# A change to a kernel

A Trainium2 kernel in Tile. Each change is traced through the code before it is run; then its result is given, and at the end why.

## The inputs

From the reference program:

~~~python
D_MODEL = 1024
BATCH = 1
SEQ = 1024
DEPTH = 1
MEM_LEN = 256
RET_HEADS = 8
RET_DK = 64
RET_DV = 64
RET_CHUNK = 128
RET_WIDTH = RET_HEADS * RET_DV
RET_THETA_BASE = 10000.0
DIFF_HEADS = 4
DIFF_DQK = 64
DIFF_DV = 2 * DIFF_DQK
DIFF_WIDTH = DIFF_HEADS * DIFF_DV
Q_BLOCK = 128
MIX_WIDTH = RET_WIDTH + DIFF_WIDTH
RET_QK_COLS = RET_HEADS * RET_DK
DIFF_QK_COLS = DIFF_HEADS * 2 * DIFF_DQK
IN_SIZES = (RET_QK_COLS, RET_QK_COLS, RET_WIDTH, RET_WIDTH, DIFF_QK_COLS, DIFF_QK_COLS, DIFF_WIDTH)
IN_COLS = 2 * RET_QK_COLS + 2 * RET_WIDTH + 2 * DIFF_QK_COLS + DIFF_WIDTH
XATTN_HEADS = 4
XATTN_DH = D_MODEL // XATTN_HEADS
FFN_HIDDEN = -(-(8 * D_MODEL) // (3 * 256)) * 256
EPS = 1e-6
kernel_name = "hymba_retention_diffattn_memxattn_swiglu"
_drawn_inputs = setup_inputs
def setup_inputs(seed: int = 0) -> dict:
    key = jax.random.key(seed)
    ks = jax.random.split(key, 24)
    f32 = jnp.float32
    def w(k, shape, fan_in):
        return jax.random.normal(k, shape, f32) * (fan_in ** -0.5)
    def gain(k, shape):
        return 1.0 + 0.02 * jax.random.normal(k, shape, f32)
    L = DEPTH
    return {
        "x": jax.random.normal(ks[0], (BATCH, SEQ, D_MODEL), f32),
        "mem": jax.random.normal(ks[1], (BATCH, MEM_LEN, D_MODEL), f32),
        "norm_mix": gain(ks[2], (L, D_MODEL)),
        "w_in": w(ks[3], (L, D_MODEL, IN_COLS), D_MODEL),
        "diff_q_gain": gain(ks[4], (L, DIFF_DQK)),
        "diff_k_gain": gain(ks[5], (L, DIFF_DQK)),
        "diff_lambda": 0.1 * jax.random.normal(ks[6], (L, 4, DIFF_DQK), f32),
        "diff_subln": gain(ks[7], (L, DIFF_DV)),
        "group_scale": gain(ks[8], (L, MIX_WIDTH)),
        "w_out": w(ks[9], (L, MIX_WIDTH, D_MODEL), MIX_WIDTH),
        "norm_x": gain(ks[10], (L, D_MODEL)),
        "norm_mem": gain(ks[11], (L, D_MODEL)),
        "xq": w(ks[12], (L, D_MODEL, D_MODEL), D_MODEL),
        "xkv": w(ks[13], (L, D_MODEL, 2 * D_MODEL), D_MODEL),
        "xq_gain": gain(ks[14], (L, XATTN_DH)),
        "xk_gain": gain(ks[15], (L, XATTN_DH)),
        "xo": w(ks[16], (L, D_MODEL, D_MODEL), D_MODEL),
        "norm_ffn": gain(ks[17], (L, D_MODEL)),
        "w_gate": w(ks[18], (L, D_MODEL, FFN_HIDDEN), D_MODEL),
        "w_up": w(ks[19], (L, D_MODEL, FFN_HIDDEN), D_MODEL),
        "w_down": w(ks[20], (L, FFN_HIDDEN, D_MODEL), FFN_HIDDEN),
    }
def setup_inputs(seed=0):
    import zlib
    import numpy as np
    out = dict(_drawn_inputs(seed))
    spreads = {}
    factors = {'diff_q_gain': 6.183,
     'diff_k_gain': 5.316,
     'diff_subln': 5.216,
     'group_scale': 4.805,
     'norm_x': 8.0,
     'norm_mem': 8.0,
     'xq_gain': 8.0,
     'xk_gain': 8.0,
     'norm_ffn': 13.698}
    for name, (base, spread) in spreads.items():
        noise = np.random.default_rng([zlib.crc32(name.encode()), seed]).standard_normal(out[name].shape)
        drawn = base * np.exp(spread * noise) if base else spread * noise
        out[name] = __import__('jax').numpy.asarray(drawn.astype(out[name].dtype))
    for name, factor in factors.items():
        out[name] = (out[name] * factor).astype(out[name].dtype)
    return out
~~~

## The kernel

This version passes the check below.

~~~python
from contextlib import ExitStack
import numpy as np
import concourse.bacc as bacc
import concourse.bass as bass
import concourse.tile as tile
from concourse import bass_utils, mybir
F32 = mybir.dt.float32
F32R = mybir.dt.float32r
I32 = mybir.dt.int32
AF = mybir.ActivationFunctionType
ALU = mybir.AluOpType
AX = mybir.AxisListType
P = 128
S = 1024
D = 1024
NT = 8
KB = 8
M = 256
HID = 2816
NH = HID // P
EPS = 1e-6
MAGIC = 0x5F3759DF
FFN_CHUNKS = [4, 4, 4, 4, 4, 2]
G_MIX, G_MEM, G_GS, G_SUB, G_DQ, G_DK, G_XQ, G_XK = 0, 8, 16, 24, 25, 26, 27, 29
NG = 31
U_RET, U_DIF, U_OUT, U_KV, U_XQ, U_XO, U_GU, U_DN = 0, 16, 28, 36, 52, 60, 68, 112
NU = 134
NW, NST, NT4, NH1, NH5, LEAD = 11, 3, 6, 12, 8, 4
TC = {}
def body(ctx, tc, a, out):
    nc = tc.nc
    ve, sc, gp, sp = nc.vector, nc.scalar, nc.gpsimd, nc.sync
    class pe:
        @staticmethod
        def matmul(*args, **kw):
            return tc.keep_in_program_order(nc.tensor.matmul(*args, **kw))
        @staticmethod
        def transpose(*args, **kw):
            return tc.keep_in_program_order(nc.tensor.transpose(*args, **kw))
    cp = ctx.enter_context(tc.tile_pool(name="const", bufs=1))
    big = ctx.enter_context(tc.tile_pool(name="big", bufs=2))
    stp = ctx.enter_context(tc.tile_pool(name="stp", bufs=NST))
    up = ctx.enter_context(tc.tile_pool(name="up", bufs=NW))
    kvp = ctx.enter_context(tc.tile_pool(name="kvp", bufs=2))
    tp4 = ctx.enter_context(tc.tile_pool(name="tp4", bufs=NT4))
    sm = ctx.enter_context(tc.tile_pool(name="sm", bufs=2))
    drp = ctx.enter_context(tc.tile_pool(name="drp", bufs=1, space=bass.MemoryType.DRAM))
    ps_mm = ctx.enter_context(tc.tile_pool(name="ps_mm", bufs=2, space=bass.MemoryType.PSUM))
    ps_s = ctx.enter_context(tc.tile_pool(name="ps_s", bufs=2, space=bass.MemoryType.PSUM))
    ps_ms = ctx.enter_context(tc.tile_pool(name="ps_ms", bufs=2, space=bass.MemoryType.PSUM))
    def t4(name, dt=F32):
        return tp4.tile([P, 1024], dt, tag="t4", name=name)
    def kv8(name, dt=F32):
        return kvp.tile([P, 2, 1024], dt, tag="kv", name=name)
    def mm(name):
        return ps_mm.tile([P, 512], F32, tag="mm", name=name)
    def ms(name):
        return ps_ms.tile([P, 512], F32, tag="ms", name=name)
    def s2(name):
        return ps_s.tile([P, 1024], F32, tag="S", name=name)
    def small(n, tag, name):
        return sm.tile([P, n], F32, tag=tag, name=name)
    def bc(ap, n):
        return ap.unsqueeze(2).broadcast_to([ap.shape[0], ap.shape[1], n])
    def low(eng, dst, src, hi):
        eng.tensor_tensor(out=dst, in0=src, in1=hi.bitcast(F32), op=ALU.subtract)
    def raw(name):
        return stp.tile([P, 1024], F32, tag="st", name=name)
    def unit(i, name, eng=None, pool=None, heng=None, stage=raw):
        st = stage(f"st_{name}")
        sp.dma_start(st, a["w"][i])
        hi, lo = ((pool or up).tile([P, 1024], F32R, tag="w", name=f"u{x}_{name}") for x in "hl")
        if heng is None:
            sc.copy(hi, st)
        else:
            heng.tensor_copy(hi, st)
        low(eng or gp, lo, st, hi)
        return hi, lo
    def mm3(ps, pairs, start=True, stop=True):
        n = len(pairs)
        for i, ((lh, ll), (rh, rl)) in enumerate(pairs):
            pe.matmul(ps, lh, rh, start=start and i == 0, stop=False)
            pe.matmul(ps, lh, rl, start=False, stop=False)
            pe.matmul(ps, ll, rh, start=False, stop=stop and i == n - 1)
    def mmf(ps, pairs):
        n = len(pairs)
        for i, (l, r) in enumerate(pairs):
            pe.matmul(ps, l, r, start=i == 0, stop=i == n - 1)
    def rsqrt(ss, n, mean, name):
        xh = small(32, "rs_x", f"rx_{name}")[:, :n]
        y = small(32, "rs_y", f"ry_{name}")[:, :n]
        w = small(32, "rs_w", f"rw_{name}")[:, :n]
        ve.tensor_scalar(out=ss, in0=ss, scalar1=mean, scalar2=EPS, op0=ALU.mult, op1=ALU.add)
        ve.tensor_scalar(out=xh, in0=ss, scalar1=-0.5, scalar2=None, op0=ALU.mult)
        ve.tensor_scalar(out=y.bitcast(I32), in0=ss.bitcast(I32), scalar1=1, scalar2=None,
                         op0=ALU.logical_shift_right)
        ve.tensor_scalar(out=y.bitcast(I32), in0=y.bitcast(I32), scalar1=-1, scalar2=MAGIC,
                         op0=ALU.mult, op1=ALU.add)
        for it in range(3):
            ve.tensor_tensor(out=w, in0=y, in1=y, op=ALU.mult)
            ve.tensor_tensor(out=w, in0=w, in1=xh, op=ALU.mult)
            dst = ss if it == 2 else y
            ve.scalar_tensor_tensor(out=dst, in0=w, scalar=1.5, in1=y, op0=ALU.add, op1=ALU.mult)
    def halves(name):
        return [big.tile([P, KB, 2, 512], F32R, tag="A", name=f"{name}{h}") for h in range(2)]
    def tok(hv, k, t):
        ap = hv[t // 4]
        o = (t % 4) * P
        return ap[:, k, 0, o:o + P], ap[:, k, 1, o:o + P]
    p1 = ExitStack()
    c1 = p1.enter_context(tc.tile_pool(name="c1", bufs=1))
    h1p = p1.enter_context(tc.tile_pool(name="h1p", bufs=NH1))
    h5p = p1.enter_context(tc.tile_pool(name="h5p", bufs=NH5))
    uqp = p1.enter_context(tc.tile_pool(name="uqp", bufs=2))
    t4p = p1.enter_context(tc.tile_pool(name="t4p", bufs=3))
    def h1(name, dt=F32):
        return h1p.tile([P, 256], dt, tag="h1", name=name)
    def t4b(name):
        return t4p.tile([P, 1024], F32, tag="t4b", name=name)
    def h5(name):
        return h5p.tile([P, P], F32, tag="h5", name=name)
    def const(pool, name, shape, eng=gp):
        t = pool.tile(list(shape), F32, tag=name, name=name)
        eng.dma_start(t, a[name])
        return t
    gains = const(cp, "gains", (P, NG), eng=sc)
    xT = halves("xT")
    order = [("d", 0), ("r", 0), ("d", 1), ("r", 1), ("d", 2), ("r", 2), ("d", 3), ("r", 3)]
    def load_group(kind, g):
        if kind == "r":
            return [unit(U_RET + 4 * g + i, f"r{g}_{i}") for i in range(4)]
        return [unit(U_DIF + 3 * g + i, f"d{g}_{i}", pool=uqp if i == 0 else up) for i in range(3)]
    def load_xT(q, j):
        st = raw(f"xs{q}_{j}")
        s3 = st.rearrange("p (k t) -> p k t", k=4)
        sp.dma_start(s3, a["xT"][:, 4 * j:4 * j + 4, 256 * q:256 * q + 256])
        hv, o = xT[q // 2], 256 * (q % 2)
        for i in range(4):
            k = 4 * j + i
            g = gains[:, G_MIX + k:G_MIX + k + 1]
            sc.activation(hv[:, k, 0, o:o + 256], s3[:, i], AF.Copy, scale=g)
            ve.scalar_tensor_tensor(out=hv[:, k, 1, o:o + 256], in0=s3[:, i], scalar=g,
                                    in1=hv[:, k, 0, o:o + 256].bitcast(F32), op0=ALU.mult, op1=ALU.subtract)
    rstd = cp.tile([P, NT], F32, tag="rstd", name="rstd")
    rstd2 = cp.tile([P, NT], F32, tag="rstd2", name="rstd2")
    def token_norm(q):
        for t in (2 * q, 2 * q + 1):
            xt = t4(f"x_{t}")
            sp.dma_start(xt, a["x"][t])
            sc.activation(xt, xt, AF.Square, accum_out=rstd[:, t:t + 1])
        sl = rstd[:, 2 * q:2 * q + 2]
        with tc.high_priority():
            rsqrt(sl, 2, 1.0 / D, f"x{q}")
        ve.tensor_tensor(out=rstd2[:, 2 * q:2 * q + 2], in0=sl, in1=sl, op=ALU.mult)
        for t in (2 * q, 2 * q + 1):
            gp.tensor_scalar(out=tab[:, t], in0=tab[:, t], scalar1=rstd[:, t:t + 1], scalar2=None, op0=ALU.mult)
    w0 = [unit(U_DIF, "d0_0", eng=ve, pool=uqp)]
    load_xT(0, 0)
    load_xT(0, 1)
    w0 += [unit(U_DIF + i, f"d0_{i}", eng=(ve, gp)[i - 1], heng=ve, stage=t4) for i in (1, 2)]
    ones = const(cp, "ones", (P, 3))
    ident = const(cp, "ident", (P, P))
    tab = const(c1, "tab", (P, NT, 2, 32))
    causal = const(c1, "causal", (P, P))
    zeta = const(c1, "zeta", (P, 8))
    token_norm(0)
    for q in range(1, 4):
        load_xT(q, 0)
        load_xT(q, 1)
        token_norm(q)
    lam_t = t4("lam_t")
    lamv = lam_t[:, 0:256].rearrange("p (a d) -> p a d", a=4)
    gp.dma_start(lamv, a["lamv"])
    lp = lam_t[:, 256:384].rearrange("p (a d) -> p a d", a=2)
    lsum = small(2, "lsum", "lsum")
    neglam = cp.tile([P, 1], F32, tag="neglam", name="neglam")
    ve.tensor_tensor(out=lp, in0=lamv[:, 0::2, :], in1=lamv[:, 1::2, :], op=ALU.mult)
    ve.tensor_reduce(out=lsum, in_=lp, axis=AX.X, op=ALU.add)
    sc.activation(lsum, lsum, AF.Exp)
    ve.tensor_tensor(out=neglam, in0=lsum[:, 1:2], in1=lsum[:, 0:1], op=ALU.subtract)
    ve.tensor_scalar(out=neglam, in0=neglam, scalar1=-0.2, scalar2=None, op0=ALU.add)
    gx = cp.tile([P, 11], F32, tag="gx", name="gx")
    ve.tensor_scalar(out=gx[:, 0:4], in0=gains[:, G_GS:G_GS + 4], scalar1=0.5, scalar2=None, op0=ALU.mult)
    ve.tensor_scalar(out=gx[:, 4:8], in0=gains[:, G_GS + 4:G_GS + 8], scalar1=gains[:, G_SUB:G_SUB + 1],
                     scalar2=0.8, op0=ALU.mult, op1=ALU.mult)
    ve.tensor_scalar(out=gx[:, 8:9], in0=gains[:, G_DK:G_DK + 1], scalar1=0.125, scalar2=None, op0=ALU.mult)
    ve.tensor_scalar(out=gx[:, 9:11], in0=gains[:, G_XK:G_XK + 2], scalar1=1.0 / 16, scalar2=None, op0=ALU.mult)
    ve.tensor_tensor(out=gx[:, 9:11], in0=gx[:, 9:11], in1=gains[:, G_XQ:G_XQ + 2], op=ALU.mult)
    Rs = []
    for i in range(2):
        r = c1.tile([P, P], F32, tag=f"R{i}", name=f"R{i}")
        gp.memset(r, 0.0)
        Rs.append(r)
    mix_d = drp.tile([KB, P, S], F32, tag="mix", name="mix_d")
    mixT = [None, None]
    def to_mix(om, kb, gain):
        mx = []
        def half(h, last):
            pt = ms(f"mt_{kb}_{h}")
            for t in range(4):
                pe.transpose(pt[:, t * P:t * P + P], om[:, (4 * h + t) * P:(4 * h + t + 1) * P], ident)
            if last:
                sc.activation(mixT[h][:, kb, 0, :], pt, AF.Copy, scale=gain)
                ve.scalar_tensor_tensor(out=mixT[h][:, kb, 1, :], in0=pt, scalar=gain,
                                        in1=mixT[h][:, kb, 0, :].bitcast(F32), op0=ALU.mult, op1=ALU.subtract)
                return
            if h == 0:
                mx.append(t4(f"mx{kb}"))
            sc.activation(mx[0][:, 512 * h:512 * h + 512], pt, AF.Copy, scale=gain)
            if h == 1:
                sp.dma_start(mix_d[kb], mx[0])
        return [lambda last: half(0, last), lambda last: half(1, last)]
    log_g = np.log1p(-(2.0 ** (-5.0 - np.arange(8))))
    pend2, pend3 = [], []
    def cols(u, k, n, o=0, w=None):
        kk = 1024 // n
        b = n * (k % kk) + o
        w = n if w is None else w
        hi, lo = u[k // kk]
        return hi[:, b:b + w], lo[:, b:b + w]
    class Ret:
        def __init__(self, g, w):
            self.g, self.w = g, w
            self.msk = c1.tile([P, 2, P], F32, tag="msk", bufs=2, name=f"msk{g}")
            gp.dma_start(self.msk, a["msk"][:, g])
            self.xi = c1.tile([P, P], F32, tag="xi", bufs=2, name=f"xi{g}")
            gp.dma_start(self.xi, a["xi"][:, g])
            self.o, self.rg = t4b(f"ro{g}"), t4b(f"rg{g}")
            self.st = {}
        def gemm(self, t, i):
            if i == 0:
                self.ps = mm(f"g_r{self.g}_{t}")
            g, ps = self.g, self.ps
            mm3(ps, [(tok(xT, k, t), cols(self.w, k, 512)) for k in (2 * i, 2 * i + 1)], start=i == 0, stop=i == 3)
            if i < 3:
                return
            A, B, qk, v = (h1(f"r{x}{g}_{t}") for x in "ABqv")
            v = v[:, 0:P]
            self.st[t] = qk, v
            r32 = lambda ap: ap.rearrange("p (a b) -> p a b", b=32)
            src = r32(ps[:, 0:256])
            cosb = tab[:, t, 0:1, :].broadcast_to([P, 8, 32])
            sinb = tab[:, t, 1:2, :].broadcast_to([P, 8, 32])
            A, B, dst = r32(A), r32(B), r32(qk)
            ve.tensor_tensor(out=A, in0=src, in1=cosb, op=ALU.mult)
            ve.tensor_tensor(out=B, in0=src, in1=sinb, op=ALU.mult)
            gp.tensor_tensor(out=dst[:, 0::2, :], in0=A[:, 0::2, :], in1=B[:, 1::2, :], op=ALU.subtract)
            gp.tensor_tensor(out=dst[:, 1::2, :], in0=A[:, 1::2, :], in1=B[:, 0::2, :], op=ALU.add)
            sc.activation(v, ps[:, 256:384], AF.Copy, scale=rstd[:, t:t + 1])
            sc.activation(self.rg[:, t * P:t * P + P], ps[:, 384:512], AF.Copy, scale=rstd[:, t:t + 1])
        def e1(self, n):
            pass
        e3 = e1
        def m1(self, n):
            qk, v = self.st[n]
            nm = f"{self.g}_{n}"
            tp = ms(f"rt{nm}")
            pe.transpose(tp[:, 0:128], qk[:, 0:128], ident)
            pe.transpose(tp[:, 128:256], qk[:, 128:256], ident)
            self.qT, self.kT = h5(f"rqT{nm}"), h5(f"rkT{nm}")
            ve.tensor_tensor(out=self.qT, in0=tp[:, 0:128], in1=self.xi, op=ALU.mult)
            sc.copy(self.kT, tp[:, 128:256])
            if n < NT - 1:
                self.kz = h5(f"rkz{nm}")
                gp.tensor_tensor(out=self.kz.rearrange("p (h d) -> p h d", h=2),
                                 in0=qk[:, 128:256].rearrange("p (h d) -> p h d", h=2),
                                 in1=bc(zeta[:, 2 * self.g:2 * self.g + 2], 64), op=ALU.mult)
            pend2.append(lambda: self.m2(n))
            pend3.append(lambda: self.m3(n))
        def m2(self, n):
            nm = f"{self.g}_{n}"
            qk, v = self.st[n]
            self.sk = sk = s2(f"rsk{nm}")
            for h in range(2):
                q = slice(64 * h, 64 * h + 64)
                pe.matmul(sk[:, 512 * h:512 * h + P], self.kT[q, :], self.qT[q, :], start=True, stop=True)
            if n < NT - 1:
                pe.matmul(sk[:, 128:256], self.kz, v, start=True, stop=True)
            self.scm = h1(f"rsc{nm}").rearrange("p (h c) -> p h c", h=2)
            ve.tensor_tensor(out=self.scm, in0=sk.rearrange("p (h c) -> p h c", h=2)[:, :, 0:P], in1=self.msk,
                             op=ALU.mult)
        def m3(self, n):
            g = self.g
            qk, v = self.st.pop(n)
            sk = self.sk
            ops = ms(f"rop{g}_{n}")
            if n > 0:
                pe.matmul(ops[:, 0:128], self.qT, Rs[(n - 1) % 2], start=True, stop=False)
            for h in range(2):
                pe.matmul(ops[:, 64 * h:64 * h + 64], self.scm[:, h, :], v[:, 64 * h:64 * h + 64],
                          start=n == 0, stop=n == 0 or h == 1)
            if n < NT - 1:
                for h in range(2):
                    q = slice(64 * h, 64 * h + 64)
                    dst = Rs[n % 2][q, q]
                    kv = sk[q, 128 + 64 * h:192 + 64 * h]
                    if n == 0:
                        ve.tensor_copy(dst, kv)
                    else:
                        ve.scalar_tensor_tensor(out=dst, in0=Rs[(n - 1) % 2][q, q],
                                                scalar=float(np.exp(log_g[2 * g + h] * P)),
                                                in1=kv, op0=ALU.mult, op1=ALU.add)
            sc.copy(self.o[:, n * P:n * P + P], ops[:, 0:128])
            if n == NT - 1:
                self.finish()
        def finish(self):
            g, o, rg = self.g, self.o, self.rg
            ss = small(16, "ss16", f"rss{g}")
            p64 = lambda ap: ap.rearrange("p (a d) -> p a d", d=64)
            sqs = []
            def f0(last):
                sqs.append(t4(f"rsq{g}"))
                sc.activation(sqs[0], o, AF.Square)
                ve.tensor_reduce(out=ss, in_=p64(sqs[0]), axis=AX.X, op=ALU.add)
            def f1(last):
                sc.activation(sqs[0], rg, AF.Tanh, scale=0.5)
                rsqrt(ss, 16, 1.0 / 64, f"r{g}")
            def f2(last):
                ve.scalar_tensor_tensor(out=rg, in0=sqs[0], scalar=1.0, in1=rg, op0=ALU.add, op1=ALU.mult)
                gp.tensor_tensor(out=rg, in0=rg, in1=o, op=ALU.mult)
            def f3(last):
                ve.tensor_tensor(out=p64(o), in0=p64(rg), in1=bc(ss, 64), op=ALU.mult)
            fins.extend([f0, f1, f2, f3] + to_mix(o, g, gx[:, g:g + 1]))
    class Diff:
        def __init__(self, g, w):
            self.g, self.w = g, w
            self.kT = kv8(f"dkT{g}", F32R)
            self.kv = kvp.tile([P, NT, 2 * P], F32, tag="kv", name=f"dkv{g}")
            self.o = t4b(f"do{g}")
            self.q, self.ks, self.ss = {}, {}, {}
        def qgemm(self, p, i):
            w, g = self.w, self.g
            nm = f"{g}_{p}"
            if i == 0:
                self.psq = mm(f"q{nm}")
            ps = self.psq
            hv, o = xT[p // 2], 256 * (p % 2)
            mm3(ps[:, 0:256], [(cols(w[:1], k, 128), (hv[:, k, 0, o:o + 256], hv[:, k, 1, o:o + 256]))
                               for k in range(4 * i, 4 * i + 4)], start=i == 0, stop=i == 1)
            if i == 0:
                return
            gq = gains[:, G_DQ:G_DQ + 1]
            qh, ql, sq = h1(f"dqh{nm}", F32R), h1(f"dql{nm}", F32R), h1(f"dqs{nm}")
            sc.activation(qh, ps[:, 0:256], AF.Copy, scale=gq)
            sc.activation(sq, ps[:, 0:256], AF.Square)
            ve.scalar_tensor_tensor(out=ql, in0=ps[:, 0:256], scalar=gq, in1=qh.bitcast(F32),
                                    op0=ALU.mult, op1=ALU.subtract)
            self.q[p] = qh, ql, sq
        def kvgemm(self, t, k0, k1):
            if k0 == 0:
                self.ps = mm(f"kv{self.g}_{t}")
            mm3(self.ps[:, 0:256], [(tok(xT, k, t), cols(self.w[1:], k, 256)) for k in range(k0, k1)],
                start=k0 == 0, stop=k1 == KB)
        def gemm(self, t, i):
            if t % 2 == 0:
                if i < 2:
                    self.qgemm(t // 2, i)
                    return
                k0, k1 = 4 * (i - 2), 4 * (i - 1)
            else:
                k0, k1 = 2 * i, 2 * i + 2
            self.kvgemm(t, k0, k1)
            if i == 3:
                sc.activation(self.kv[:, t, :], self.ps[:, 0:256], AF.Copy, scale=rstd[:, t:t + 1])
                self.ks[t] = self.kv[:, t, 0:P]
        def e1(self, t):
            g = self.g
            nm = f"{g}_{t}"
            kn = self.ks[t]
            sp_ = ms(f"dss{nm}")
            pe.matmul(sp_[:, 0:2], self.q[t // 2][2][:, (t % 2) * P:(t % 2) * P + P], ones[:, 0:2],
                      start=True, stop=True)
            ss = sm.tile([P, 4], F32, tag="dss", bufs=6, name=f"dsm{nm}")
            self.ss[t] = ss
            sk = h5(f"dks{nm}")
            sc.activation(sk, kn, AF.Square)
            p64 = lambda ap: ap.rearrange("p (a d) -> p a d", d=64)
            ve.tensor_reduce(out=ss[:, 0:2], in_=p64(sk), axis=AX.X, op=ALU.add)
            ve.tensor_scalar(out=ss[:, 2:4], in0=sp_[:, 0:2], scalar1=rstd2[:, t:t + 1], scalar2=None, op0=ALU.mult)
            rsqrt(ss, 4, 1.0 / 64, f"d{nm}")
            ve.tensor_tensor(out=p64(kn), in0=p64(kn), in1=bc(ss[:, 0:2], 64), op=ALU.mult)
            ve.tensor_scalar(out=ss[:, 2:4], in0=ss[:, 2:4], scalar1=rstd[:, t:t + 1], scalar2=None, op0=ALU.mult)
        def e3(self, t):
            tp = ms(f"dkt{self.g}_{t}")
            pe.transpose(tp[:, 0:P], self.ks.pop(t), ident)
            dst = slice(P * t, P * t + P)
            gk = gx[:, 8:9]
            sc.activation(self.kT[:, 0, dst], tp[:, 0:P], AF.Copy, scale=gk)
            ve.scalar_tensor_tensor(out=self.kT[:, 1, dst], in0=tp[:, 0:P], scalar=gk,
                                    in1=self.kT[:, 0, dst].bitcast(F32), op0=ALU.mult, op1=ALU.subtract)
        def m1(self, i):
            g = self.g
            qh, ql, _ = self.q[i // 2]
            n = (i + 1) * P
            nm = f"{g}_{i}"
            e = i % 2
            rq = self.ss[i][:, 2:4]
            nmx, Z, rz, cf = (sm.tile([P, 2], F32, tag=x, bufs=3, name=f"{x}{nm}") for x in ("nmx", "Z", "rz", "cf"))
            pp = []
            for m in range(2):
                s = s2(f"s{nm}_{m}")
                q = slice(64 * m, 64 * m + 64)
                lq = (qh[q, e * P:e * P + P], ql[q, e * P:e * P + P])
                for c0 in range(0, n, 512):
                    c1_ = min(n, c0 + 512)
                    mm3(s[:, c0:c1_], [(lq, (self.kT[q, 0, c0:c1_], self.kT[q, 1, c0:c1_]))])
                ve.tensor_tensor(out=s[:, n - P:n], in0=s[:, n - P:n], in1=causal, op=ALU.add)
                ve.tensor_reduce(out=nmx[:, m:m + 1], in_=s[:, :n], axis=AX.X, op=ALU.max, negate=True)
                ve.tensor_tensor(out=nmx[:, m:m + 1], in0=nmx[:, m:m + 1], in1=rq[:, m:m + 1], op=ALU.mult)
                pt = t4(f"p{nm}_{m}")
                sc.activation(pt[:, :n], s[:, :n], AF.Exp, bias=nmx[:, m:m + 1], scale=rq[:, m:m + 1],
                              accum_out=Z[:, m:m + 1])
                pp.append(pt)
            ve.reciprocal(rz, Z)
            ve.scalar_tensor_tensor(out=cf[:, 0:1], in0=Z[:, 0:1], scalar=neglam, in1=rz[:, 1:2],
                                    op0=ALU.mult, op1=ALU.mult)
            p0, p1_ = pp
            ve.scalar_tensor_tensor(out=p0[:, :n], in0=p1_[:, :n], scalar=cf[:, 0:1], in1=p0[:, :n],
                                    op0=ALU.mult, op1=ALU.add)
            late2.append(lambda: self.m2(i, p0))
            late3.append(lambda: self.m3(i, rz))
        def m2(self, i, p0):
            nm = f"{self.g}_{i}"
            self.aT = t4(f"aT{nm}")
            for b in range(0, i + 1, 4):
                tp = ms(f"pt{nm}_{b}")
                nb = min(4, i + 1 - b)
                for j in range(nb):
                    pe.transpose(tp[:, j * P:j * P + P], p0[:, (b + j) * P:(b + j + 1) * P], ident)
                dst = self.aT[:, b * P:(b + nb) * P]
                if (b // 4 + i) % 2:
                    sc.copy(dst, tp[:, :nb * P])
                else:
                    ve.tensor_copy(dst, tp[:, :nb * P])
        def m3(self, i, rz):
            av = ms(f"av{self.g}_{i}")
            mmf(av[:, :P], [(self.aT[:, j * P:j * P + P], self.kv[:, j, P:2 * P]) for j in range(i + 1)])
            sc.activation(self.o[:, i * P:i * P + P], av[:, :P], AF.Copy, scale=rz[:, 0:1])
            if i == NT - 1:
                self.finish()
        def finish(self):
            g, o = self.g, self.o
            ss = small(16, "ss16", f"doss{g}")[:, :8]
            def f0(last):
                sq = t4(f"dosq{g}")
                sc.activation(sq, o, AF.Square)
                ve.tensor_reduce(out=ss, in_=sq.rearrange("p (a d) -> p a d", d=P), axis=AX.X, op=ALU.add)
            def f1(last):
                rsqrt(ss, 8, 1.0 / P, f"do{g}")
            def f2(last):
                o3 = o.rearrange("p (a d) -> p a d", d=P)
                ve.tensor_tensor(out=o3, in0=o3, in1=bc(ss, P), op=ALU.mult)
            fins.extend([f0, f1, f2] + to_mix(o, 4 + g, gx[:, 4 + g:5 + g]))
    class Mem:
        def __init__(self):
            self.h, self.l = ([t4(f"memT{x}{i}", F32R) for i in range(2)] for x in "hl")
            for j in range(2):
                st = raw(f"memTs{j}")
                sp.dma_start(st, a["memT"][:, 4 * j:4 * j + 4, :].rearrange("p k t -> p (k t)"))
                for i in range(4):
                    k = 4 * j + i
                    gm = gains[:, G_MEM + k:G_MEM + k + 1]
                    sl = slice(256 * i, 256 * i + 256)
                    sc.activation(self.h[j][:, sl], st[:, sl], AF.Copy, scale=gm)
                    ve.scalar_tensor_tensor(out=self.l[j][:, sl], in0=st[:, sl], scalar=gm,
                                            in1=self.h[j][:, sl].bitcast(F32), op0=ALU.mult, op1=ALU.subtract)
            self.rm = cp.tile([P, 2], F32, tag="rm", name="rm")
            for t in range(2):
                mt = t4(f"mem{t}")
                sp.dma_start(mt, a["mem"][t])
                sc.activation(mt, mt, AF.Square, accum_out=self.rm[:, t:t + 1])
            rsqrt(self.rm, 2, 1.0 / D, "m")
            self.kn = kv8("kn")
            self.vx = kv8("vx")
            self.ssk = small(8, "ssk", "ssk")
            self.u = {}
        def load(self, c):
            if c < 8:
                self.u[c] = [unit(U_KV + 2 * c + i, f"kv{c}_{i}", eng=ve if i else gp) for i in range(2)]
        def gemm(self, c, i):
            t, h = divmod(i, 2)
            if i == 0:
                self.load(c + 2)
            if h == 0:
                self.ps = mm(f"xkv_{c}_{t}")
            ps = self.ps
            b = lambda k: slice(256 * (k % 4) + t * P, 256 * (k % 4) + t * P + P)
            mm3(ps[:, 0:256], [((self.h[k // 4][:, b(k)], self.l[k // 4][:, b(k)]), cols(self.u[c], k, 256))
                               for k in range(4 * h, 4 * h + 4)], start=h == 0, stop=h == 1)
            if h == 0:
                return
            dst = (self.kn if c < 4 else self.vx)[:, t, 256 * (c % 4):256 * (c % 4) + 256]
            sc.activation(dst, ps[:, 0:256], AF.Copy, scale=self.rm[:, t:t + 1])
            if c < 4:
                sq = h1(f"ksq{c}_{t}")
                sc.activation(sq, dst, AF.Square, accum_out=self.ssk[:, 4 * t + c:4 * t + c + 1])
            if t == 0:
                return
            load_mix(c)
            if c == 3:
                rsqrt(self.ssk, 8, 1.0 / 256, "kx")
                for j in range(2):
                    k3 = self.kn[:, j].rearrange("p (h d) -> p h d", d=256)
                    ve.tensor_tensor(out=k3, in0=k3, in1=bc(self.ssk[:, 4 * j:4 * j + 4], 256), op=ALU.mult)
    fins, late2, late3 = [], [], []
    objs, ws = {}, {0: w0}
    mem = None
    def item(n):
        if n >= 64:
            return mem, n - 64
        gi = n // NT
        if gi not in objs:
            kind, g = order[gi]
            objs[gi] = (Ret if kind == "r" else Diff)(g, ws[gi])
            if gi + 1 < len(order):
                ws[gi + 1] = load_group(*order[gi + 1])
        return objs[gi], n % NT
    def call(name, n):
        if 0 <= n < 64:
            o, t = item(n)
            getattr(o, name)(t)
    def gemm(n, parts=range(4)):
        for i in parts:
            o, t = item(n)
            o.gemm(t, i)
    kord = [g + (4 if kind == "d" else 0) for kind, g in order]
    def load_mix(i):
        if i >= len(kord) - 1:
            return
        kb = kord[i]
        st = raw(f"mixs{kb}")
        sp.dma_start(st, mix_d[kb])
        for h in range(2):
            sl = slice(512 * h, 512 * h + 512)
            sc.copy(mixT[h][:, kb, 0, :], st[:, sl])
            low(ve, mixT[h][:, kb, 1, :], st[:, sl], mixT[h][:, kb, 0, :])
    def run_fin(last=False):
        if fins:
            fins.pop(0)(last)
    def drain(lst):
        todo = list(lst)
        lst.clear()
        for f in todo:
            f()
    for n in range(LEAD):
        gemm(n, (0, 1))
        if n == LEAD - 1:
            call("e1", n - 3)
            gemm(n, (2,))
            call("e1", n - 2)
            gemm(n, (3,))
            call("e1", n - 1)
        else:
            gemm(n, (2, 3))
    for n in range(64):
        if n + LEAD == 64:
            mixT[:] = halves("mix")
        if n == 60:
            mem = Mem()
            mem.load(0)
            mem.load(1)
        pend2[:], pend3[:] = late2, late3
        late2.clear()
        late3.clear()
        if n:
            call("m1", n)
            gemm(n + LEAD, (0,))
            call("e1", n + LEAD - 1)
            gemm(n + LEAD, (1,))
            call("e3", n + LEAD - 2)
            drain(pend2)
        else:
            gemm(LEAD, (0, 1))
            call("e3", 0)
            call("e1", LEAD - 1)
            call("e3", 1)
            call("m1", 0)
            call("e3", 2)
        gemm(n + LEAD, (2,))
        run_fin()
        gemm(n + LEAD, (3,))
        drain(pend3)
    while len(fins) > 2:
        run_fin(True)
    for n in range(64 + LEAD, 72):
        gemm(n)
        if n > 64 + LEAD:
            run_fin(True)
    kn, vx = mem.kn, mem.vx
    p1.close()
    bp = ctx.enter_context(tc.tile_pool(name="bp", bufs=1))
    xr = bp.tile([P, NT, D], F32, tag="B", name="xr")
    xnp = ctx.enter_context(tc.tile_pool(name="xnp", bufs=2))
    def add_res(t, c, ps):
        sl = xr[:, t, 512 * c:512 * c + 512]
        ve.tensor_tensor(out=sl, in0=ps, in1=sl, op=ALU.add)
    def normed(dst, t, grow, name):
        sq = t4(f"sq_{name}")
        r = small(1, "rn", f"r_{name}")
        sc.activation(sq, xr[:, t, :], AF.Square, accum_out=r)
        rsqrt(r, 1, 1.0 / D, name)
        xn = xnp.tile([P, 1024], F32, tag="xn", name=f"xn_{name}")
        ve.scalar_tensor_tensor(out=xn, in0=xr[:, t, :], scalar=r, in1=grow, op0=ALU.mult, op1=ALU.mult)
        def fin():
            pt = s2(f"tr_{name}")
            for k in range(KB):
                pe.transpose(pt[:, k * P:k * P + P], xn[:, k * P:k * P + P], ident)
            hv, o = dst[t // 4], (t % 4) * P
            p3 = pt.rearrange("p (k t) -> p k t", t=P)
            sc.copy(hv[:, :, 0, o:o + P], p3)
            low(ve, hv[:, :, 1, o:o + P], p3, hv[:, :, 0, o:o + P])
        return fin
    def gain_row(name):
        g = t4(name)
        sp.dma_start(g, a[name])
        return g
    grow = gain_row("g_x")
    hT = [None, None]
    mend = []
    def put(dst, name, t):
        if t % 4 == 0:
            dst[t // 4] = big.tile([P, KB, 2, 512], F32R, tag="A", name=f"{name}{t // 4}")
    for c in range(2):
        u = [unit(U_OUT + 4 * c + i, f"wo{c}_{i}", eng=ve if i % 2 else gp) for i in range(4)]
        for t in range(NT):
            ps = mm(f"wo_{c}_{t}")
            mm3(ps, [(tok(mixT, k, t), cols(u, k, 512)) for k in kord])
            xt = t4(f"xres_{c}_{t}")[:, 0:512]
            sp.dma_start(xt, a["x"][t][:, 512 * c:512 * c + 512])
            ve.tensor_tensor(out=xr[:, t, 512 * c:512 * c + 512], in0=ps, in1=xt, op=ALU.add)
            if len(mend) == 2:
                mend.pop(0)()
            if c == 1:
                put(hT, "hT", t)
                mend.append(normed(hT, t, grow, f"x{t}"))
    h3 = [None, None]
    hd = {}
    def head(h):
        uq = [unit(U_XQ + 2 * h + i, f"xq{h}_{i}") for i in range(2)]
        uo = [unit(U_XO + 2 * h + i, f"xo{h}_{i}") for i in range(2)]
        vh = tp4.tile([P, 2, 2, 256], F32R, tag="t4", name=f"xv{h}")
        vsl = vx[:, :, 256 * h:256 * h + 256]
        sc.copy(vh[:, :, 0, :], vsl)
        low(gp, vh[:, :, 1, :], vsl, vh[:, :, 0, :])
        hd[h] = [uq, uo, vh, None]
    def head_k(h):
        kT = tp4.tile([P, 2, 2, 256], F32R, tag="t4", name=f"xkT{h}")
        tp = ms(f"xkt{h}")
        for i in range(2):
            for t in range(2):
                pe.transpose(tp[:, i * 256 + t * P:i * 256 + t * P + P],
                             kn[:, t, 256 * h + i * P:256 * h + i * P + P], ident)
        for i in range(2):
            gk = gx[:, 9 + i:10 + i]
            sc.activation(kT[:, i, 0, :], tp[:, i * 256:i * 256 + 256], AF.Copy, scale=gk)
            ve.scalar_tensor_tensor(out=kT[:, i, 1, :], in0=tp[:, i * 256:i * 256 + 256], scalar=gk,
                                    in1=kT[:, i, 0, :].bitcast(F32), op0=ALU.mult, op1=ALU.subtract)
        hd[h][3] = kT
    def two(ap):
        return ap.rearrange("p (i t) -> p i t", i=2)
    def part2(name, src):
        t = tp4.tile([P, 2, 2, 256], F32R, tag="t4", name=name)
        sc.copy(t[:, :, 0, :], src)
        low(ve, t[:, :, 1, :], src, t[:, :, 0, :])
        return t
    st = {}
    def xG(n):
        h, p = divmod(n, 4)
        if p == 0:
            head(h)
        uq = hd[h][0]
        hv, o = hT[p // 2], 256 * (p % 2)
        ps = mm(f"xq{n}")
        for i in range(2):
            mm3(ps[:, 256 * i:256 * i + 256],
                [(cols(uq, k, 256, i * P, P), (hv[:, k, 0, o:o + 256], hv[:, k, 1, o:o + 256])) for k in range(KB)])
        sq = t4(f"xsq{n}")[:, 0:512]
        qT = part2(f"xqT{n}", two(ps))
        sc.activation(sq, ps, AF.Square)
        ve.tensor_tensor(out=sq[:, 0:256], in0=sq[:, 0:256], in1=sq[:, 256:512], op=ALU.add)
        st[n] = [qT, sq]
    def xS(n):
        h, p = divmod(n, 4)
        qT, sq = st[n]
        kT = hd[h][3]
        sp_ = ms(f"xss{n}")
        for e in range(2):
            pe.matmul(sp_[:, e:e + 1], sq[:, e * P:e * P + P], ones[:, 2:3], start=True, stop=True)
        rq = small(2, "rq", f"rq{n}")
        ve.tensor_copy(rq, sp_[:, 0:2])
        rsqrt(rq, 2, 1.0 / 256, f"q{n}")
        s = s2(f"xs{n}")
        for e in range(2):
            mm3(s[:, 256 * e:256 * e + 256],
                [((qT[:, i, 0, e * P:e * P + P], qT[:, i, 1, e * P:e * P + P]), (kT[:, i, 0, :], kT[:, i, 1, :]))
                 for i in range(2)])
        nmx, Z = small(2, "xnm", f"xm{n}"), small(2, "xZ", f"xZ{n}")
        ve.tensor_reduce(out=nmx, in_=two(s[:, 0:512]), axis=AX.X, op=ALU.max, negate=True)
        ve.tensor_tensor(out=nmx, in0=nmx, in1=rq, op=ALU.mult)
        pr = t4(f"xp{n}")[:, 0:512]
        for e in range(2):
            sc.activation(pr[:, 256 * e:256 * e + 256], s[:, 256 * e:256 * e + 256], AF.Exp,
                          bias=nmx[:, e:e + 1], scale=rq[:, e:e + 1], accum_out=Z[:, e:e + 1])
        ve.reciprocal(Z, Z)
        ve.tensor_tensor(out=two(pr), in0=two(pr), in1=bc(Z, 256), op=ALU.mult)
        st[n] = pr
    def xT_(n):
        pr = st[n]
        tp = ms(f"xpt{n}")
        for mt in range(2):
            for e in range(2):
                pe.transpose(tp[:, 256 * mt + e * P:256 * mt + e * P + P],
                             pr[:, 256 * e + mt * P:256 * e + mt * P + P], ident)
        st[n] = part2(f"xpT{n}", two(tp))
    def xO(n):
        pT, vh = st[n], hd[n // 4][2]
        ot = ms(f"xot{n}")
        for i in range(2):
            mm3(ot[:, 256 * i:256 * i + 256],
                [((vh[:, mt, 0, i * P:i * P + P], vh[:, mt, 1, i * P:i * P + P]), (pT[:, mt, 0, :], pT[:, mt, 1, :]))
                 for mt in range(2)])
        st[n] = part2(f"xoT{n}", two(ot))
    def xX(n, parts=range(4)):
        h, p = divmod(n, 4)
        oT, uo = st[n], hd[h][1]
        for e, c in [divmod(i, 2) for i in parts]:
            t = 2 * p + e
            ps = mm(f"xo{n}_{e}_{c}")
            mm3(ps, [((oT[:, i, 0, e * P:e * P + P], oT[:, i, 1, e * P:e * P + P]),
                      cols(uo[i:i + 1], 0, 1024, 512 * c, 512)) for i in range(2)])
            add_res(t, c, ps)
            if h == 3 and c == 1:
                put(h3, "h3T", t)
                mend.append(normed(h3, t, hd["g"], f"f{t}"))
    xG(0)
    mend.pop(0)()
    head_k(0)
    for n in range(15):
        old = list(mend)
        mend.clear()
        xS(n)
        xG(n + 1)
        if n == 11:
            hd["g"] = gain_row("g_ffn")
        xT_(n)
        drain(old)
        if n > 0:
            xX(n - 1)
        if n % 4 == 3:
            head_k(n // 4 + 1)
        xO(n)
    xS(15)
    old = list(mend)
    mend.clear()
    xX(14)
    xT_(15)
    drain(old)
    xO(15)
    j0 = 0
    for ci, cn in enumerate(FFN_CHUNKS):
        gts, ugs = [None] * cn, {}
        def gate_up(jj, h, mid=None):
            j = j0 + jj
            if h == 0:
                ugs[jj] = [unit(U_GU + 2 * j + i, f"gu{j}_{i}") for i in range(2)]
                if jj < 2:
                    kvt = kv8(f"gT{j}", F32R)
                    gts[jj] = (kvt[:, 0], kvt[:, 1])
                else:
                    gts[jj] = (t4(f"gTh{j}", F32R), t4(f"gTl{j}", F32R))
            ug, gt = ugs[jj], gts[jj]
            ps = s2(f"gu{j}_{h}")
            for i in range(2):
                if i and mid is not None:
                    mid()
                mm3(ps[:, 512 * i:512 * i + 512],
                    [(cols(ug[i:i + 1], k, P), (h3[h][:, k, 0, :], h3[h][:, k, 1, :])) for k in range(KB)])
            sl = t4(f"sl{j}_{h}")[:, 0:512]
            hs = slice(512 * h, 512 * h + 512)
            sc.activation(sl, ps[:, 0:512], AF.Silu)
            ve.tensor_tensor(out=sl, in0=ps[:, 512:1024], in1=sl, op=ALU.mult)
            sc.copy(gt[0][:, hs], sl)
            low(gp, gt[1][:, hs], sl, gt[0][:, hs])
        if ci == 0:
            gate_up(0, 0)
            xX(15)
            mend.pop(0)()
            mend.pop(0)()
            gate_up(1, 0, lambda: drain(mend))
            gate_up(0, 1)
            gate_up(1, 1)
        for jj in range(0 if ci else 2, cn):
            gate_up(jj, 0)
            gate_up(jj, 1)
        wd = [unit(U_DN + j0 + i, f"dn{j0 + i}") for i in range(cn)]
        for t in range(NT):
            for c in range(2):
                ps = mm(f"dn{ci}_{t}_{c}")
                mm3(ps, [((gts[i][0][:, t * P:t * P + P], gts[i][1][:, t * P:t * P + P]),
                          cols(wd[i:i + 1], 0, 1024, 512 * c, 512))
                         for i in range(cn)])
                add_res(t, c, ps)
                if ci == len(FFN_CHUNKS) - 1:
                    sp.dma_start(out[t][:, 512 * c:512 * c + 512], xr[:, t, 512 * c:512 * c + 512])
        j0 += cn
def consts():
    f = np.float32
    half = 32
    inv = f(1.0) / (f(10000.0) ** np.linspace(0.0, 1.0, half, dtype=f))
    ang = np.arange(S, dtype=f)[:, None] * inv.astype(f)[None, :]
    tab = np.stack([np.cos(ang.astype(np.float64)), np.sin(ang.astype(np.float64))], axis=1)
    tab = tab.reshape(NT, P, 2, half).transpose(1, 0, 2, 3)
    log_g = np.log1p(-(2.0 ** (-5.0 - np.arange(8))))
    i = np.arange(P)
    xi = np.exp(log_g[:, None] * (i + 1.0))
    xi = np.repeat(xi.reshape(4, 2, 1, P), 64, axis=2).reshape(4, P, P).transpose(1, 0, 2)
    zeta = (np.exp(log_g[:, None] * (127.0 - i)) / 8).T
    msk = np.where(i[None, :, None] <= i[None, None, :], np.exp(-log_g[:, None, None] * (i[None, :, None] + 1.0)), 0.0) / 8
    msk = msk.reshape(4, 2, P, P).transpose(2, 0, 1, 3)
    causal = np.where(i[None, :] <= i[:, None], 0.0, -1e30)
    ones = np.stack([i < 64, i >= 64, i >= 0], axis=1)
    r = {"tab": tab, "xi": xi, "zeta": zeta, "msk": msk, "ident": np.eye(P), "causal": causal, "ones": ones}
    return {k: np.ascontiguousarray(v, dtype=f) for k, v in r.items()}
def layout(x, mem, norm_mix, w_in, diff_q_gain, diff_k_gain, diff_lambda, diff_subln, group_scale, w_out,
           norm_x, norm_mem, xq, xkv, xq_gain, xk_gain, xo, norm_ffn, w_gate, w_up, w_down):
    r = consts()
    x = x[0]
    mem = mem[0]
    r["x"] = x.reshape(NT, P, D)
    r["xT"] = x.T.reshape(KB, P, S).transpose(1, 0, 2)
    r["mem"] = mem.reshape(2, P, D)
    r["memT"] = mem.T.reshape(KB, P, M).transpose(1, 0, 2)
    w = w_in[0]
    cut = lambda o, c, i: w[:, o + c * i:o + c * i + c]
    def units(m):
        n = m.shape[1]
        kk = 1024 // n
        return m.reshape(KB // kk, kk, P, n).transpose(0, 2, 1, 3).reshape(KB // kk, P, 1024)
    u = []
    for g in range(4):
        u.append(units(np.concatenate([cut(512 * s, 128, g) for s in range(4)], axis=1)))
    for g in range(4):
        u.append(units(cut(2048, 128, g)))
        u.append(units(np.concatenate([cut(2560, 128, g), cut(3072, 128, g)], axis=1)))
    for c in range(2):
        u.append(units(w_out[0][:, 512 * c:512 * c + 512]))
    for c in range(8):
        u.append(units(xkv[0][:, 256 * c:256 * c + 256]))
    for c in range(4):
        u.append(units(xq[0][:, 256 * c:256 * c + 256]))
    u.append(xo[0].reshape(KB, P, D))
    for j in range(NH):
        for m in (w_gate[0], w_up[0]):
            u.append(units(m[:, j * P:j * P + P]))
    u.append(w_down[0].reshape(NH, P, D))
    r["w"] = np.concatenate(u)
    assert r["w"].shape == (NU, P, 1024)
    col = lambda v: v.reshape(-1, P).T
    dup = lambda v: np.concatenate([v, v])[:, None]
    r["gains"] = np.concatenate([col(norm_mix[0]), col(norm_mem[0]), col(group_scale[0]), col(diff_subln[0]),
                                 dup(diff_q_gain[0]), dup(diff_k_gain[0]), col(xq_gain[0]), col(xk_gain[0])], axis=1)
    r["g_x"] = np.broadcast_to(norm_x[0], (P, D))
    r["g_ffn"] = np.broadcast_to(norm_ffn[0], (P, D))
    r["lamv"] = np.broadcast_to(diff_lambda[0][None], (P, 4, 64))
    return {k: np.ascontiguousarray(v) for k, v in r.items()}
def build(arrays):
    nc = bacc.Bacc("TRN2", target_bir_lowering=False, num_devices=1)
    aps = {k: nc.dram_tensor(f"in_{k}_dram", v.shape, mybir.dt.from_np(v.dtype), kind="ExternalInput").ap()
           for k, v in arrays.items()}
    out = nc.dram_tensor("out_0_dram", (NT, P, D), F32, kind="ExternalOutput").ap()
    with tile.TileContext(nc, **TC) as tc:
        with ExitStack() as ctx:
            body(ctx, tc, aps, out)
    return nc
def kernel(**inputs):
    arrays = layout(**{k: np.asarray(v) for k, v in inputs.items()})
    nc = build(arrays)
    if not nc.is_finalized():
        nc.finalize()
    feed = {f"in_{k}_dram": v for k, v in arrays.items()}
    r = bass_utils.run_bass_kernel_spmd(nc, [feed], core_ids=[0])
    return r.results[0]["out_0_dram"].reshape(1, S, D)
~~~

## The check

Each version is built for the chip and then run in the instruction-level simulator with its race detector on. The run must end, and the outputs must be finite and agree with the reference within bounds. A version can fail by a data race, a semaphore race, a deadlock, NaN or inf, wrong values, a read of memory that it has not written, or a refusal by the build. The simulator fills memory that was never written with NaN and refuses most reads of bytes that still belong to an earlier tile. Tile gives a tile its slot at its first write; tiles of one tag take their slots in the order in which the code first writes them, while other ready work may be reordered; a deadlock over slots is found when the kernel is built.

## Change 1, to the kernel above

~~~diff
--- before.py
+++ after.py
@@ -130,11 +130,14 @@
         if kind == "r":
             return [unit(U_RET + 4 * g + i, f"r{g}_{i}") for i in range(4)]
         return [unit(U_DIF + 3 * g + i, f"d{g}_{i}", pool=uqp if i == 0 else up) for i in range(3)]
-    def load_xT(q, j):
-        st = raw(f"xs{q}_{j}")
+    sqs = {}
+    def load_xT(q, j, stage):
+        st = stage(f"xs{q}_{j}")
         s3 = st.rearrange("p (k t) -> p k t", k=4)
         sp.dma_start(s3, a["xT"][:, 4 * j:4 * j + 4, 256 * q:256 * q + 256])
         hv, o = xT[q // 2], 256 * (q % 2)
+        sqs[q, j] = t4b(f"xsq{q}_{j}")
+        gp.tensor_tensor(out=sqs[q, j], in0=st, in1=st, op=ALU.mult)
         for i in range(4):
             k = 4 * j + i
             g = gains[:, G_MIX + k:G_MIX + k + 1]
@@ -144,30 +147,30 @@
     rstd = cp.tile([P, NT], F32, tag="rstd", name="rstd")
     rstd2 = cp.tile([P, NT], F32, tag="rstd2", name="rstd2")
     def token_norm(q):
-        for t in (2 * q, 2 * q + 1):
-            xt = t4(f"x_{t}")
-            sp.dma_start(xt, a["x"][t])
-            sc.activation(xt, xt, AF.Square, accum_out=rstd[:, t:t + 1])
+        ps = ms(f"xn{q}")
+        for e in range(2):
+            for k in range(KB):
+                o = 256 * (k % 4) + e * P
+                pe.matmul(ps[:, e:e + 1], sqs[q, k // 4][:, o:o + P], ones[:, 2:3], start=k == 0, stop=k == KB - 1)
         sl = rstd[:, 2 * q:2 * q + 2]
         with tc.high_priority():
+            ve.tensor_copy(sl, ps[:, 0:2])
             rsqrt(sl, 2, 1.0 / D, f"x{q}")
         ve.tensor_tensor(out=rstd2[:, 2 * q:2 * q + 2], in0=sl, in1=sl, op=ALU.mult)
         for t in (2 * q, 2 * q + 1):
             gp.tensor_scalar(out=tab[:, t], in0=tab[:, t], scalar1=rstd[:, t:t + 1], scalar2=None, op0=ALU.mult)
     w0 = [unit(U_DIF, "d0_0", eng=ve, pool=uqp)]
-    load_xT(0, 0)
-    load_xT(0, 1)
-    w0 += [unit(U_DIF + i, f"d0_{i}", eng=(ve, gp)[i - 1], heng=ve, stage=t4) for i in (1, 2)]
-    ones = const(cp, "ones", (P, 3))
-    ident = const(cp, "ident", (P, P))
-    tab = const(c1, "tab", (P, NT, 2, 32))
-    causal = const(c1, "causal", (P, P))
-    zeta = const(c1, "zeta", (P, 8))
-    token_norm(0)
+    ones = const(cp, "ones", (P, 3), eng=sc)
+    load_xT(0, 0, raw)
+    load_xT(0, 1, raw)
+    w0 += [unit(U_DIF + i, f"d0_{i}", eng=ve, heng=ve, stage=t4) for i in (1, 2)]
+    ident = const(cp, "ident", (P, P), eng=sc)
+    tab = const(c1, "tab", (P, NT, 2, 32), eng=sc)
+    causal = const(c1, "causal", (P, P), eng=sc)
+    zeta = const(c1, "zeta", (P, 8), eng=sc)
     for q in range(1, 4):
-        load_xT(q, 0)
-        load_xT(q, 1)
-        token_norm(q)
+        load_xT(q, 0, t4 if q < 3 else raw)
+        load_xT(q, 1, t4 if q < 3 else raw)
     lam_t = t4("lam_t")
     lamv = lam_t[:, 0:256].rearrange("p (a d) -> p a d", a=4)
     gp.dma_start(lamv, a["lamv"])
@@ -552,6 +555,8 @@
             call("e1", n - 1)
         else:
             gemm(n, (2, 3))
+        if n % 2 == 0:
+            token_norm(n // 2)
     for n in range(64):
         if n + LEAD == 64:
             mixT[:] = halves("mix")
@@ -576,6 +581,8 @@
             call("e3", 1)
             call("m1", 0)
             call("e3", 2)
+        if n in (0, 2):
+            token_norm(2 + n // 2)
         gemm(n + LEAD, (2,))
         run_fin()
         gemm(n + LEAD, (3,))
~~~

### Trace

1. Hunks in the diff's order.
 - `load_xT(q, j, stage)`: the staging tile comes from `raw` (tag "st", 3 slots) or `t4` (6 slots). A new [128,1024] fp32 tile `sqs[q, j]` (tag "t4b", 3 slots) is written by a GpSimd multiply.
 - `token_norm`: loads of `a["x"]` and the ScalarE `accum_out` go. In come 16 matmuls into two columns of an `ms` tile, a VectorE copy into `rstd`, then rsqrt as before.
 - Prologue: `ones` is loaded earlier; constants move to the ScalarE DMA queue; the `low` call for `d0_2` moves to VectorE, so every `low` call for w0 is there; every `token_norm` call is removed; q = 1, 2 stage in `t4`.
 - Lead loop: `token_norm(n // 2)` after the gemm for n = 0, 2.
 - Main loop: `token_norm(2)` at n = 0 and `token_norm(3)` at n = 2, before `gemm(n + LEAD, (2,))`.

2. Square operands. `gp.tensor_tensor(out=sqs[q, j], in0=st, in1=st, op=ALU.mult)` has all operands in SBUF, which GpSimd may read and write. It reads the full [128,1024] that `sp.dma_start(s3, ...)` fills: 4 blocks k by 256 tokens. The matmul slice `o = 256 * (k % 4) + e * P` with `sqs[q, k // 4]` picks block k and 128 tokens: for k = 5, e = 1, it is tile j = 1, columns 384..511. The data is raw x without gains, as the mean square needs. The sum over k and partitions covers all 1024 features. These values are right.

3. PSUM of `token_norm`. Is the second group, column 1, harmful to column 0 in the same bank? Group e = 0 runs its 8 matmuls to the end before e = 1 starts, and `pe.matmul` keeps program order. The Trainium skill (PSUM) states that a start clears the bits of the bank and not the data, so column 0 keeps its finished sum. `ve.tensor_copy(sl, ps[:, 0:2])` reads one PSUM input and writes SBUF, which is legal. `ones[:, 2:3]` is the all-ones column (`i >= 0`), loaded by a DMA written before any use. Nothing wrong here.

4. Slots of "t4b". First-write order is sqs00, sqs01, sqs10, sqs11, sqs20, sqs21, sqs30, sqs31, then `do0`. Three slots hold sqs00, sqs01, sqs10. Does the fourth wait for ever? `token_norm(0)` frees two, so sqs11 and sqs20 go in. `token_norm(1)`, at lead n = 2, frees sqs10 and sqs11, so sqs21 and sqs30 go in. `token_norm(2)`, at main n = 0, frees sqs20 and sqs21, so sqs31 and `do0` go in. `do0` is first written in `m3(0)`, drained at main n = 1. `rg0` comes with item 8's gemm, at main n = 4, and `ro0` is first written in that item's `m3(0)`, at main n = 8, both after `token_norm(3)`. Every wait points backward.

5. Staging slots. "st" takes st_d0_0, xs0_0, xs0_1, then xs3_0, xs3_1, then the r0 units. xs3_1 is held until sqs31, that is until `token_norm(2)`; the r0 units use the other slots and are needed from main n = 4. "t4" takes two w0 stages and four xs tiles, six in all. `lam_t` follows in a slot freed by a w0 stage, whose readers need only VectorE. xs2_1 is held until `token_norm(1)`, before `m1(0)` asks for its p tiles. No cycle over slots appears.

6. Who writes `rstd` before each reader, now that the calls moved? The only writers are inside `token_norm`. Besides the reads through `sl` inside `token_norm`, the readers are:
 - `Diff.gemm` at i == 3: `sc.activation(self.kv[:, t, :], self.ps[:, 0:256], AF.Copy, scale=rstd[:, t:t + 1])`;
 - `e1`: `rstd2[:, t:t + 1]` and `rstd[:, t:t + 1]`;
 - `Ret.gemm`, and the `tab` scaling.

 `order[0]` is `("d", 0)`, so items 0 to 7 are `Diff` with t = n.

7. Lead loop by hand.
 - n = 0: `gemm(0, (0, 1))` runs the q half. The else branch runs `gemm(0, (2, 3))`. With t = 0, part 3 gives k0, k1 = 4, 8; `kvgemm` ends the group, and `if i == 3` emits the activation with `scale=rstd[:, 0:1]`. Only then does `if n % 2 == 0: token_norm(0)` write columns 0 and 1. Does an earlier line write column 0? In the passing version `token_norm(0)` ran in the prologue; both prologue calls are deleted. `rstd = cp.tile(...)` writes nothing.
 - n = 1: column 1 has been written.
 - n = 2: `gemm(2, (2, 3))` reads `rstd[:, 2:3]`, while `token_norm(1)`, which writes columns 2 and 3, comes after it.
 - n = 3: column 3 has been written.

8. Could Tile's scheduling put `token_norm(0)` before that read? Dependencies follow the order in which the code issues the accesses. A read written before the write becomes a write-after-read edge, so the write of column 0 is held until the activation has read it. `tc.high_priority()` raises priority among ready instructions and does not reverse that edge. The suspicion stands: column 0 is read before anything has written it, on every schedule.

9. Main loop for contrast. n = 0: `token_norm(2)` precedes `gemm(4, (2,))` and part 3, so column 4 is written before it is read. n = 1 reads column 5. n = 2: `token_norm(3)` precedes part 3 of item 6. n = 3 reads column 7. `e1(0)` at lead n = 3 and `e1(4)` at main n = 1 find `rstd2` written. The `tab` scaling precedes the first `Ret` gemm at main n = 4. The late order is confined to items 0 and 2.

10. How it shows. For column 0 the tile has no slot yet at the read, since the slot comes with the first write; whether the build already objects there is not decided by the printed lines. If it runs, the scale operand is memory that nobody wrote, filled with NaN. The value would go into `kv[:, 0, :]`, whose first half `e1(0)` squares and normalises and whose second half feeds the attention product. So NaN output would only follow the unwritten read.

11. Weighing. Squares, PSUM groups, operand legality and slot order hold. The certain fault is the read of `rstd[:, 0:1]` in `gemm(0, (2, 3))` ahead of `token_norm(0)`, repeated for column 2. It is met in the first item, before any other effect. The forecast is a failure by a read of memory never written, with a build refusal or NaN as the less likely names for the same fault.

Verdict before the run: it reads memory that it has not written, or goes out of bounds (chance of passing: 4 in 100).

### Result

The version read memory that it had not written, or went out of bounds.

~~~text
RuntimeError: Attempt to read data for sbuf tensor rstd_106 (id: 9) accessed memory that's uninitialized
~~~

## Trying a fix

Steps 6 and 7 found this fault: the uninitialized `rstd_106` is `rstd`, read by part 3 of items 0 and 2 before `token_norm(0)` and `token_norm(1)`. A repair must issue each norm before its item's part 3, within the lead loop, keeping the matmul form.

~~~diff
--- before.py
+++ after.py
@@ -548,4 +548,6 @@
     for n in range(LEAD):
         gemm(n, (0, 1))
+        if n % 2 == 0:
+            token_norm(n // 2)
         if n == LEAD - 1:
             call("e1", n - 3)
@@ -556,6 +558,4 @@
         else:
             gemm(n, (2, 3))
-        if n % 2 == 0:
-            token_norm(n // 2)
     for n in range(64):
         if n + LEAD == 64:
~~~

Columns 0, 1 and then 2, 3 are now written before parts 2 and 3 of items 0 and 2, matching the main loop. The norms need only `ones` and squares: `sqs[1, 1]` takes a slot freed by `token_norm(0)`, so no wait over the three "t4b" slots points forward. The "ms" order stays xn0, xn1, then the first `e1`, and no space is added. A slot deadlock from the new order, or a race hidden by the early stop, is the remaining risk, judged small. Chance of passing: 89 in 100.

The patched version passed the check.

The run confirms the earlier calls and the slot plan; the patched version was not run on a chip. The patch cures the fault, but parts 2 and 3 of items 0 and 2 now queue behind 16 norm matmuls. "must issue each norm [...] within the lead loop" is too strict: a call just before that loop also precedes the read. "The norms need only `ones` and squares" omits `tab`, which `token_norm` scales. "no wait over the three "t4b" slots points forward" is false in code order: `sqs[1, 1]` is written in the prologue, and its slot is freed by the matmuls of `token_norm(0)`, which stand later, in the lead loop. That is no deadlock, because neither those matmuls nor the ones ahead of them need `sqs[1, 1]`.

## Why change 1 failed

The deciding rule, that a read must follow its writer in issue order, comes from the code; the stop comes from the message. Before the change, `token_norm(0)` and the loop over q stood ahead of the lead loop and protected the activation.

A chip would be harmed too (not run): by the code, the scale would be whatever those SBUF bytes held, and the value half `self.kv[:, j, P:2 * P]` is never renormalised per token.

The trace in hindsight. The forecast was right. Step 7 decided it, by running the lead loop, and step 8 rightly refused the hope that scheduling or `tc.high_priority()` would reverse the order.

Step 10 left open whether the build would object first; the message is a refused read of data, so the program was built and run. The patched version keeps the slot plan of steps 4 and 5 and only makes the two lead-loop calls earlier, and its pass fits their finding of no deadlock. The sentence "Every wait points backward" in step 4 is false in code order: the writes of `sqs[1, 1]` and of the squares for q = 2 and 3 stand in the prologue and wait for norm matmuls written later. What rules out a deadlock is that each norm that frees a slot needs only squares that already have theirs or get one from an earlier norm. It also leaves the main-loop calls of step 9 where they were.

To carry over. When a statistic's computation is moved from a prologue into a software-pipelined loop, run the trips by hand until every column has been read once, and find, for each reader of each column, the writing call that precedes it in the code; Tile orders a write placed after a read behind that read.
